# A change to a kernel

A Trainium2 kernel in Tile for eight cores. Each change is traced through the code before it is run; then its result is given, and at the end why.

## The inputs

From the reference program:

~~~python
D_MODEL = 1024
BATCH = 1
SEQ = 512
DEPTH = 1
CHUNK = 64
MIX_WIDTH = D_MODEL
A_HEADS = 8
A_KV_HEADS = 2
A_HEAD_DIM = 64
A_WIDTH = A_HEADS * A_HEAD_DIM
WINDOW = 128
WINDOW_CHUNKS = max(1, round(WINDOW / CHUNK))
B_HEADS = 4
B_KEY_DIM = 128
B_VAL_DIM = 128
B_WIDTH = B_HEADS * B_VAL_DIM
ROPE_BASE = 10000.0
GN_EPS = 1e-5
REL_BUCKETS = 32
REL_MAX_DIST = 128
N_GROUPS = 4
EXPERTS_PER_GROUP = 4
N_EXPERTS = N_GROUPS * EXPERTS_PER_GROUP
TOP_K_IN_GROUP = 2
D_EXPERT = 512
RMS_EPS = 1e-6
IN_SPLITS = [A_WIDTH, A_KV_HEADS * A_HEAD_DIM, A_KV_HEADS * A_HEAD_DIM,
             B_HEADS * B_KEY_DIM, B_HEADS * B_KEY_DIM, B_WIDTH, B_WIDTH]
IN_COLS = sum(IN_SPLITS)
kernel_name = "hymba_swa_sink_retention_hier_moe"
_drawn_inputs = setup_float32
def setup_float32(seed: int = 0) -> dict:
    key = jax.random.key(0)
    ks = jax.random.split(key, 17)
    f = jnp.float32
    nrm = lambda k, shape, s: jax.random.normal(k, shape, f) * s
    return {
        "x": nrm(ks[0], (BATCH, SEQ, D_MODEL), 1.0),
        "norm1_g": 1.0 + nrm(ks[1], (DEPTH, D_MODEL), 0.01),
        "w_in": nrm(ks[2], (DEPTH, D_MODEL, IN_COLS), D_MODEL ** -0.5),
        "attn_sinks": nrm(ks[3], (DEPTH, A_HEADS), 0.5),
        "rel_bias": nrm(ks[4], (REL_BUCKETS, A_HEADS), 0.5),
        "ret_gn_g": 1.0 + nrm(ks[5], (DEPTH, B_WIDTH), 0.01),
        "w_out": nrm(ks[6], (DEPTH, MIX_WIDTH, D_MODEL), MIX_WIDTH ** -0.5),
        "norm2_g": 1.0 + nrm(ks[7], (DEPTH, D_MODEL), 0.01),
        "router_group_w": nrm(ks[8], (DEPTH, D_MODEL, N_GROUPS), D_MODEL ** -0.5),
        "router_group_b": nrm(ks[9], (DEPTH, N_GROUPS), 0.01),
        "router_expert_w": nrm(ks[10], (DEPTH, D_MODEL, N_EXPERTS), D_MODEL ** -0.5),
        "router_expert_b": nrm(ks[11], (DEPTH, N_EXPERTS), 0.01),
        "w_gate": nrm(ks[12], (DEPTH, N_EXPERTS, D_MODEL, D_EXPERT), D_MODEL ** -0.5),
        "w_up": nrm(ks[13], (DEPTH, N_EXPERTS, D_MODEL, D_EXPERT), D_MODEL ** -0.5),
        "w_down": nrm(ks[14], (DEPTH, N_EXPERTS, D_EXPERT, D_MODEL), D_EXPERT ** -0.5),
        "final_norm_g": 1.0 + nrm(ks[15], (D_MODEL,), 0.01),
    }
def setup_float32(seed=0):
    import zlib
    import numpy as np
    out = dict(_drawn_inputs(seed))
    spreads = {}
    factors = {'norm1_g': 3.044,
     'attn_sinks': 64.0,
     'ret_gn_g': 5.344,
     'norm2_g': 4.455,
     'router_group_b': 36.768,
     'router_expert_b': 16.765,
     'final_norm_g': 32.846}
    for name, (base, spread) in spreads.items():
        noise = np.random.default_rng([zlib.crc32(name.encode()), seed]).standard_normal(out[name].shape)
        drawn = base * np.exp(spread * noise) if base else spread * noise
        out[name] = __import__('jax').numpy.asarray(drawn.astype(out[name].dtype))
    for name, factor in factors.items():
        out[name] = (out[name] * factor).astype(out[name].dtype)
    return out
def setup_inputs():
    return {k: jnp.asarray(v).astype(jnp.bfloat16) for k, v in setup_float32(0).items()}
~~~

## The kernel

This version passes the check below. Parts that the changes do not touch are left out, as marked.

~~~python
import math
import numpy as np
from concourse import mybir
import concourse.bass as bass
F32 = mybir.dt.float32
BF = mybir.dt.bfloat16
I32 = mybir.dt.int32
ALU = mybir.AluOpType
ACT = mybir.ActivationFunctionType
AX = mybir.AxisListType
CORES = ("core_a", "core_b", "hbm")
CAP = 96
G8 = [list(range(8))]
def input_shard_spec():
    return {
        "w_gate": (None, CORES, None, None),
        "w_up": (None, CORES, None, None),
        "w_down": (None, CORES, None, None),
    }
def _bucket(rel):
    n = np.abs(rel)
    large = 8 + (
        np.log(np.maximum(n, 1).astype(np.float32) / np.float32(8))
        / np.float32(math.log(16))
        * np.float32(8)
    ).astype(np.int32)
    large = np.minimum(large, 15)
    return np.where(rel > 0, 16, 0) + np.where(n < 8, n, large)
# ... lines 29 to 73 left out
    cb = np.zeros((128, 4 * 128 + 256), np.float32)
# ... lines 75 to 82 left out
def kernel(tc, ins, outs):
    nc = tc.nc
    pid = nc.partition_id()
    T = {k: nc.inline_tensor(v, name="tab_" + k) for k, v in _tables().items()}
    scr = nc.dram_tensor("bias_scratch", [8 * 319], BF, kind="Internal")
# ... lines 88 to 90 left out
    V, S, P, PE = nc.vector, nc.scalar, nc.gpsimd, nc.tensor
    from contextlib import ExitStack
    with ExitStack() as es:
        cp = es.enter_context(tc.sbuf_pool(name="cp", bufs=1))
        wp = es.enter_context(tc.sbuf_pool(name="wp", bufs=2))
        def T1(shape, dt, name, tag=None):
            return cp.tile(shape, dt, name=name, tag=tag or name)
        def after(inst, other, sync=False):
            kind = mybir.DependencyClass.Sync if sync else mybir.DependencyClass.NoSync
            name = other if isinstance(other, str) else other.ins.name
            tc.add_manual_dep(inst.ins, name, mybir.DependencyInfo(kind, mybir.DependencyReason.DATA), reason="order")
        half = pid % 2
        duo = pid // 2
        def pinned(eng):
            last = [None]
            class Pin:
                def __getattr__(self, op):
                    f = getattr(eng, op)
                    def call(*args, **kw):
                        inst = f(*args, **kw)
                        if last[0] is not None:
                            after(inst, last[0])
                        last[0] = inst
                        return inst
                    return call
            return Pin()
        PE, V, S, P = pinned(nc.tensor), pinned(nc.vector), pinned(nc.scalar), pinned(nc.gpsimd)
        ij = T1([128, 256], BF, "ij")
        xt = T1([128, 3, 1024], BF, "xt", "s0")
        g8 = T1([16, 128], BF, "g8")
        oh = T1([32, 319], BF, "oh")
        rb = T1([32, 8], BF, "rb")
        nc.sync.dma_start(out=xt[:, 1, :], in_=x[bass.ds(256 * half, 128), :])
        nc.sync.dma_start(out=xt[0:64, 0, :], in_=x[bass.ds(192 * half, 64), :])
        nc.scalar.dma_start(out=rb[:], in_=ins["rel_bias"][:, :])
        nc.scalar.dma_start(out=oh[:], in_=T["onehot"][:, :])
        nc.scalar.dma_start(out=ij[:], in_=T["ij"][:, :])
        nc.scalar.dma_start(out=g8[0:8], in_=ins["norm1_g"][0].rearrange("(k p) -> k p", p=128))
        nc.scalar.dma_start(out=g8[8:16], in_=ins["norm2_g"][0].rearrange("(k p) -> k p", p=128))
        nc.sync.dma_start(out=xt[:, 2, :], in_=x[bass.ds(256 * half + 128, 128), :])
        win = T1([128, 8, 832], BF, "win", "s3")
        wv = w_in.rearrange("(k p) c -> p k c", p=128)
        def load_win(src, dst, n):
            return nc.sync.dma_start(out=win[:, :, dst : dst + n], in_=wv[:, :, bass.ds(src, n)])
        rot = T1([128, 2, 2, 256], F32, "rot")
        def load_rot(g):
            nc.sync.dma_start(
                out=rot[:, :, g, :], in_=T["rot"][bass.ds(pid, 1), :, :, g : g + 1, :].rearrange("o p t g c -> (o p) t (g c)")
            )
        load_win(1280 + 128 * duo, 0, 128)
# ... lines 141 to 150 left out
        ident = c32[:, 0:128]
# ... lines 152 to 155 left out
        dec = T1([128, 128], F32, "dec")
        nc.gpsimd.dma_start(out=dec[:], in_=T["dec"][bass.ds(duo, 1)].rearrange("o m n -> (o m) n"))
        gnb = T1([128, 128], BF, "gnb")
        nc.gpsimd.dma_start(out=gnb[:], in_=ins["ret_gn_g"][0:1, bass.ds(128 * duo, 128)].partition_broadcast(128))
        amask = T1([128, 2, 192], BF, "amask")
        nc.gpsimd.dma_start(out=amask[:], in_=T["amask"][bass.ds(half, 1)].rearrange("o p t c -> (o p) t c"))
        identb = ij[:, 0:128]
        mhalf = T1([128, 4], F32, "mhalf")
        V.memset(mhalf[:], -0.5)
        def rsqrt(o, i, eps):
            V.tensor_scalar(o, i, eps, None, ALU.add)
            return P.tensor_tensor(o, o, mhalf[0 : o.shape[0], 0 : o.shape[1]], ALU.pow)
        fp_ctx = tc.psum_pool(name="fp", bufs=4)
        fp = fp_ctx.__enter__()
        pj_ctx = tc.psum_pool(name="pjp", bufs=4)
        pjp = pj_ctx.__enter__()
        def PS(shape, name, dt=F32):
            return fp.tile(shape, dt, name=name, tag="a")
        def PJ(name):
            return pjp.tile([128, 512], F32, name=name, tag="pj")
        zt = T1([128, 512], BF, "zt")
        V.memset(zt[:], 0.0)
        ones = T1([128, 128], F32, "ones")
        P.memset(ones[:], 1.0)
        wps = PS([128, 512], "wps")
        def idle(n):
            for _ in range(n):
                PE.matmul(wps[:], lhsT=zt[:, 0:128], rhs=zt[:], start=True, stop=True)
        idle(5)
        g12 = T1([128, 16], F32, "g12")
        gps = PS([128, 16], "gps", BF)
        PE.transpose(gps[:], g8[:], identb[0:16, 0:16])
        V.tensor_scalar(g12[:], gps[:], 32.0, None, ALU.mult)
        idle(1)
        rbd = T1([32, 2], BF, "rbd")
        P.tensor_copy(rbd[:], rb[:, bass.ds(2 * duo, 2)])
        fps = PS([2, 319], "fps")
        PE.matmul(fps[:], lhsT=rbd[:], rhs=oh[:], start=True, stop=True)
        fsb = T1([2, 319], BF, "fsb")
        S.activation(fsb[:], fps[:], ACT.Copy, scale=8.0)
        hk = T1([128, 2, 192], BF, "hk")
        for h in range(2):
            f = fsb[h : h + 1, :]
            nc.gpsimd.dma_start(out=hk[:, h, :], in_=bass.AP(f.tensor, f.offset, [list(f.ap[0]), [1, 128], [1, 192]]))
        ssq = T1([128, 3], F32, "ssq")
        rs1 = T1([128, 3], F32, "rs1")
        g1, g2 = g12[:, 0:8], g12[:, 8:16]
        junk = wp.tile([128, 1024], BF, name="junk")
        V.scalar_tensor_tensor(junk[:], xt[:, 1, :], 1.0, xt[:, 1, :], ALU.mult, ALU.mult, accum_out=ssq[:, 1:2])
        junk = wp.tile([128, 1024], BF, name="junk")
        S.activation(junk[:], xt[:, 2, :], ACT.Square, accum_out=ssq[:, 2:3])
        xh = T1([128, 8, 320], BF, "xh", "s1")
        xl = T1([128, 8, 320], BF, "xl", "s2")
        toks = (slice(0, 64), slice(64, 192), slice(192, 320))
        pk = [PJ("pk0"), PJ("pk1")]
        def part(out, t, k, c0, c1):
            for n, src in enumerate((xh, xl)):
                PE.matmul(out, lhsT=src[:, k, toks[t]], rhs=win[:, k, c0:c1], start=k == 0 and n == 0, stop=k == 7 and n == 1)
        def proj(out, t, c0, c1):
            for k in range(8):
                part(out, t, k, c0, c1)
        def turned(k):
            tp = PS([128, 320], "tp")
            ks_ = slice(128 * k, 128 * k + 128)
            PE.matmul(tp[:, 64:192], lhsT=xt[:, 1, ks_], rhs=identb, start=True, stop=True)
            PE.matmul(tp[:, 0:64], lhsT=xt[0:64, 0, ks_], rhs=identb[0:64, 0:64], start=True, stop=True)
            PE.matmul(tp[:, 192:320], lhsT=xt[:, 2, ks_], rhs=identb, start=True, stop=True)
            S.activation(xh[:, k, :], tp[:], ACT.Copy, scale=g1[:, k : k + 1])
            V.scalar_tensor_tensor(xl[:, k, :], tp[:], g1[:, k : k + 1], xh[:, k, :], ALU.mult, ALU.subtract)
        for k in range(3):
            turned(k)
        rsqrt(rs1[:, 1:3], ssq[:, 1:3], 1024e-6)
        idle(2)
        for k in range(8):
            if k + 3 < 8:
                turned(k + 3)
            for t in range(2):
                part(pk[t][:, 0:128], t + 1, k, 0, 128)
        junk = wp.tile([128, 1024], BF, name="junk")
        S.activation(junk[0:64], xt[0:64, 0, :], ACT.Square, accum_out=ssq[0:64, 0:1])
        dg = T1([128, 320], F32, "dg")
        for t in range(2):
            P.tensor_scalar(dg[:, toks[t + 1]], identb, rs1[:, t + 1 : t + 2], None, ALU.mult)
        snd = T1([128, 2, 2, 128], F32, "snd")
        vt = T1([128, 2, 128], F32, "vt")
        rk = T1([128, 2, 128], F32, "rk")
# ... lines 242 to 247 left out
        def rotate(dst, src, r, tab):
            ta = wp.tile([128, 128], F32, name="ta")
            tb = wp.tile([128, 128], F32, name="tb")
            V.scalar_tensor_tensor(ta[:], src, r, tab[:, 0:128], ALU.mult, ALU.mult)
            V.scalar_tensor_tensor(tb[:, 0:64], src[:, 64:128], r, tab[:, 128:192], ALU.mult, ALU.mult)
            V.scalar_tensor_tensor(tb[:, 64:128], src[:, 0:64], r, tab[:, 192:256], ALU.mult, ALU.mult)
            V.tensor_tensor(dst, ta[:], tb[:], ALU.add)
        for t in range(2):
            r = rs1[:, t + 1 : t + 2]
            rotate(rk[:, t, :], pk[t][:, 0:128], r, rot[:, t, 0, :])
            pv = PJ("pv")
            proj(pv[:, 0:128], t + 1, 128, 256)
            S.activation(vt[:, t, :], pv[:, 0:128], ACT.Copy, scale=r)
        rsqrt(rs1[0:64, 0:1], ssq[0:64, 0:1], 1024e-6)
        P.tensor_scalar(dg[0:64, toks[0]], identb[0:64, 0:64], rs1[0:64, 0:1], None, ALU.mult)
        lst = PS([128, 128], "lst")
        for t in range(2):
            PE.matmul(lst[:], lhsT=rk[:, t, :], rhs=vt[:, t, :], start=t == 0, stop=t == 1)
        lsum = T1([128, 128], F32, "lsum")
        V.tensor_copy(lsum[:], lst[:])
        lst0 = PS([128, 128], "lst0")
        PE.matmul(lst0[:], lhsT=rk[:, 0, :], rhs=vt[:, 0, :], start=True, stop=True)
        l0g = T1([128, 128], F32, "l0g")
        S.activation(l0g[:], lst0[:], ACT.Copy, scale=col[:, 1:2])
        S.copy(win[:, :, 576:640], win[:, :, 512:576])
        rall = T1([128, 8, 128], F32, "rall", "s4")
        ag = tc.collective(replica_groups=G8, shared_outs=[rall[:]], sems=1)
        cc = ag.__enter__()
        inc = cc.remote_dma_broadcast_einops(rall[:], lsum[:], remote_sem=cc.sems[0], repeat="R p f -> S p R f")
        trig_state = cc.last_trigger.ins.name
        cc.wait_inc(cc.sems[0], inc, acquire=[rall[:]])
        ag.__exit__(None, None, None)
        after(load_gb, trig_state, True)
        for t in range(2):
            pq = PJ("pq")
            proj(pq[:, 0:128], t + 1, 256, 384)
            rotate(rq[:, t, :], pq[:, 0:128], rs1[:, t + 1 : t + 2], rot[:, t, 1, :])
        hm = T1([128, 2, 2, 192], BF, "hm")
        for t in range(2):
            P.tensor_tensor(hm[:, t], hk[:], amask[:, t, :].unsqueeze(1).to_broadcast([128, 2, 192]), ALU.add)
        nsink = T1([128, 2], F32, "nsink")
        P.tensor_scalar(nsink[:], sinkb[:], -1.0, None, ALU.mult)
        gn = T1([128, 128], F32, "gn")
        P.tensor_scalar(gn[:], gnb[:], 0.5, None, ALU.mult)
        rh = T1([128, 2], F32, "rh")
        P.tensor_scalar(rh[:], rs1[:, 1:3], 0.5, None, ALU.mult)
# ... lines 294 to 297 left out
        rr_ready = P.tensor_tensor(rr[:, 1, :], l0g[:], rr[:, 0, :], ALU.add)
        def to_T(dst, src):
            tt = PS([128, 128], "tt")
            PE.transpose(tt[:], src, ident)
            S.copy(dst, tt[:])
# ... lines 303 to 321 left out
        sds, zbs, sms, pts, vgs = [], [], [], [], []
        def att_scores(t):
            c = slice(128 * t, 128 * t + 128)
            sa = [PS([128, 192], f"sa{h}") for h in range(2)]
            for h in range(2):
                PE.matmul(sa[h][:], lhsT=ij[:, 128:256], rhs=hm[:, t, h], start=True, stop=False)
            for h in range(2):
                hp_ = slice(64 * h, 64 * h + 64)
                PE.matmul(sa[h][:], lhsT=aqT[hp_, c], rhs=akT[hp_, 128 * t : 128 * t + 192], start=False, stop=True)
            return sa
        def ret_scores(t):
            sp_ = PJ("sps")[:, 0:128]
            PE.matmul(sp_, lhsT=kT[:, t, :], rhs=qT[:, t, :], start=True, stop=True)
            sd = T1([128, 128], F32, f"sd{t}")
            V.tensor_tensor(sd[:], sp_, dec[:], ALU.mult)
            sds.append(sd)
        def softmax(t, sa):
            sm = T1([128, 16], F32, f"sm{t}")
            for h in range(2):
                V.tensor_reduce(sm[:, h : h + 1], sa[h][:], AX.X, ALU.max)
            V.scalar_tensor_tensor(sm[:, 2:4], sm[:, 0:2], -0.125, nsink[:], ALU.mult, ALU.min)
            for h in range(2):
                S.activation(ptl[t][:, h, 64:256], sa[h][:], ACT.Exp, bias=sm[:, 2 + h : 3 + h], scale=0.125, accum_out=sm[:, 4 + h : 5 + h])
            V.tensor_tensor(sm[:, 6:8], sm[:, 2:4], nsink[:], ALU.subtract)
            S.activation(sm[:, 8:10], sm[:, 6:8], ACT.Exp)
            sms.append(sm)
        def probs(t):
            k0 = 64 if t == 0 else 0
            kk = 128 - k0
            sm = sms[t]
            pT = PS([128, 2, 2, 128], "pT")
            for h in range(2):
                PE.transpose(pT[0:kk, 0, h, :], ptl[t][:, h, k0:128], ident)
                PE.transpose(pT[:, 1, h, :], ptl[t][:, h, 128:256], ident)
            pTs = T1([128, 2, 2, 128], F32, f"pTs{t}")
            S.copy(pTs[0:kk, 0], pT[0:kk, 0])
            V.tensor_copy(pTs[:, 1], pT[:, 1])
            V.tensor_tensor(sm[:, 10:12], sm[:, 4:6], sm[:, 8:10], ALU.add)
            V.reciprocal(sm[:, 12:14], sm[:, 10:12])
            pts.append(pTs)
        def val_gate(t):
            vg = PJ("vg")
            proj(vg[:, 0:192], t + 1, 640, 832)
            vgs.append(vg)
            V.tensor_scalar(va[:, t + 1, :], vg[:, 0:64], rs1[:, t + 1 : t + 2], None, ALU.mult)
        sts = []
        def ret_out(t):
            o_ps = PJ("ops")[:, 0:128]
            PE.matmul(o_ps, lhsT=sds[t][:], rhs=vt[:, t, :], start=True, stop=False)
            PE.matmul(o_ps, lhsT=qT[:, t, :], rhs=rr[:, t, :], start=False, stop=True)
            o_sb = T1([128, 128], F32, f"o{t}")
            S.copy(o_sb[:], o_ps)
            st = T1([128, 12], F32, f"st{t}")
            V.bn_stats(st[:, 0:6], o_ps)
            V.bn_aggr(st[:, 6:8], st[:, 0:6])
            rsqrt(st[:, 8:9], st[:, 7:8], 1e-5)
            sts.append((o_sb, st))
        def ret_norm(t):
            o_sb, st = sts[t]
            gr = T1([128, 128], F32, f"gr{t}")
            S.activation(gr[:], gn[:], ACT.Copy, scale=st[:, 8:9])
            zb = T1([128, 128], F32, f"zb{t}")
            V.scalar_tensor_tensor(zb[:], o_sb[:], st[:, 6:7], gr[:], ALU.subtract, ALU.mult)
            zbs.append(zb)
        def ret_gate(t):
            th = wp.tile([128, 128], F32, name="th")
            S.activation(th[:], vgs[t][:, 64:192], ACT.Tanh, scale=rh[:, t : t + 1])
            gt = wp.tile([128, 128], F32, name="gt")
            V.scalar_tensor_tensor(gt[:], vgs[t][:, 64:192], rs1[:, t + 1 : t + 2], zbs[t][:], ALU.mult, ALU.mult)
            V.scalar_tensor_tensor(snd[:, 1, t, :], th[:], 1.0, gt[:], ALU.add, ALU.mult)
        def att_out(t):
            ya = PS([128, 2, 64], "ya")
            kk = 128 if t else 64
            for h in range(2):
                PE.matmul(ya[:, h, :], lhsT=pts[t][0:kk, 0, h, :], rhs=va[0:kk, t, :], start=True, stop=False)
                PE.matmul(ya[:, h, :], lhsT=pts[t][:, 1, h, :], rhs=va[:, t + 1, :], start=False, stop=True)
            for h in range(2):
                S.activation(snd[:, 0, t, 64 * h : 64 * h + 64], ya[:, h, :], ACT.Copy, scale=sms[t][:, 12 + h : 13 + h])
        ret_scores(0)
        ret_scores(1)
        sa = att_scores(0)
        softmax(0, sa)
        sa = att_scores(1)
        vh = PJ("vh")
        proj(vh[0:64, 0:64], 0, 640, 704)
        softmax(1, sa)
        V.tensor_scalar(va[0:64, 0, :], vh[0:64, 0:64], rs1[0:64, 0:1], None, ALU.mult)
        val_gate(0)
        ret_out(0)
        ret_out(1)
        probs(0)
        ret_norm(0)
        ret_norm(1)
        ret_gate(0)
        val_gate(1)
        probs(1)
        ret_gate(1)
        att_out(0)
        att_out(1)
        pj_ctx.__exit__(None, None, None)
        fp_ctx.__exit__(None, None, None)
        ps = es.enter_context(tc.psum_pool(name="ps", bufs=4, reuse_waits="tile"))
        pb = es.enter_context(tc.psum_pool(name="pb", bufs=2, reuse_waits="tile"))
        rcv = T1([128, 2, 2, 128], F32, "rcv")
        pieces = [(lambda y: y[:, 1]), (lambda y: y[:, 0, 0]), (lambda y: y[:, 0, 1])]
        with tc.collective(replica_groups=G8, shared_outs=[rcv[:]], sems=3) as cc:
            incs = []
            for sem, pc in zip(cc.sems, pieces):
                f = "t f" if pc is pieces[0] else "f"
                incs.append(cc.remote_dma_broadcast_einops(
                    pc(rcv), pc(snd), remote_sem=sem, rearrange=f"R (S b) {f} -> S (R b) {f}", sizes={"b": 16}
                ))
            trig_mix = cc.last_trigger.ins.name
            for sem, pc, inc in zip(cc.sems, pieces, incs):
                cc.wait_inc(sem, inc, acquire=[pc(rcv)])
        xo = T1([64, 1024], BF, "xo")
        for t in range(2):
            for hf in range(2):
                p0 = 32 * t + 16 * hf
                nc.sync.dma_start(out=xo[p0 : p0 + 16, :], in_=x[bass.ds(256 * hf + 128 * t + 16 * pid, 16), :])
        rwb = T1([128, 8, 20], BF, "rwb")
        nc.sync.dma_start(out=rwb[:, :, 0:4], in_=ins["router_group_w"][0].rearrange("(k p) e -> p k e", p=128))
        nc.sync.dma_start(out=rwb[:, :, 4:20], in_=ins["router_expert_w"][0].rearrange("(k p) e -> p k e", p=128))
        rbb = T1([64, 20], BF, "rbb")
        nc.sync.dma_start(out=rbb[:, 0:4], in_=ins["router_group_b"][0:1, :].partition_broadcast(64))
        nc.sync.dma_start(out=rbb[:, 4:20], in_=ins["router_expert_b"][0:1, :].partition_broadcast(64))
        cb = T1([128, 768], BF, "cb")
        nc.sync.dma_start(out=cb[:], in_=T["cb"][:, :])
        gfb = T1([64, 1024], BF, "gfb")
        nc.sync.dma_start(out=gfb[:], in_=ins["final_norm_g"].rearrange("(o d) -> o d", o=1).partition_broadcast(64))
        late = []
        def later(out, in_):
            late.append(nc.sync.dma_start(out=out, in_=in_))
        wo = T1([128, 8, 1024], BF, "wo")
        wov = ins["w_out"][0].rearrange("(k p) d -> p k d", p=128)
        for k in range(0, 8, 2):
            later(wo[:, k : k + 2], wov[:, k : k + 2])
        wg = T1([128, 2, 8, 512], BF, "wg")
        wu = T1([128, 2, 8, 512], BF, "wu")
        wd = T1([128, 2, 4, 1024], BF, "wd")
        for e in range(2):
            for w, src, n in ((wg, "w_gate", 4), (wu, "w_up", 4), (wd, "w_down", 2)):
                v = ins[src][0, e].rearrange("(k p) f -> p k f", p=128)
                for q in range(2):
                    later(w[:, e, n * q : n * q + n], v[:, n * q : n * q + n])
        rw = T1([128, 8, 20], F32, "rw")
        P.tensor_tensor(rw[:], rwb[:], g2.unsqueeze(2).to_broadcast([128, 8, 20]), ALU.mult)
        rbias = T1([64, 20], F32, "rbias")
        P.tensor_copy(rbias[:], rbb[:])
        mm = T1([128, 8, 2, 64], BF, "mm")
        mT = pb.tile([128, 2, 2, 4, 64], F32, name="mT", tag="pj")
        def mixed(b):
            src = mT[:, b, :, 0:2, :].rearrange("p t j (i c) -> p t (j i) c", i=2)
            for t in range(2):
                PE.transpose(mT[:, b, t, 0:2, :].rearrange("p j c -> p (j c)"), rcv[:, b, t, :], ident)
            hi = mm[:, 4 * b : 4 * b + 4, 0].rearrange("p k (t c) -> p t k c", t=2)
            lo = mm[:, 4 * b : 4 * b + 4, 1].rearrange("p k (t c) -> p t k c", t=2)
            for t in range(2):
                S.copy(hi[:, t], src[:, t])
                V.tensor_tensor(lo[:, t], src[:, t], hi[:, t], ALU.subtract)
        x1T = T1([128, 8, 64], F32, "x1T")
        x1g = T1([128, 8, 64], BF, "x1g", "rk")
        sq = T1([128, 8, 64], BF, "sq", "rq")
        xlo = T1([128, 8, 64], F32, "xlo", "pTs1")
        lgss = pb.tile([64, 2, 512], F32, name="lgss", tag="pj")
        lg_ps, ss_ps = lgss[:, 0, 0:20], lgss[:, 1, 0:1]
        pay = T1([64, 1024], BF, "pay", "pTs0")
        x1p = [ps.tile([128, 2, 2, 64], F32, name=f"x1p{g}", tag="a") for g in range(4)]
        def opened(g):
            PE.matmul(x1p[g][:].rearrange("p a b c -> p (a b c)"), lhsT=zt[:, 0:128], rhs=zt[:, 0:256], start=True, stop=False)
        def col_of(g, dd):
            return slice(128 * (2 * g + dd), 128 * (2 * g + dd) + 128)
        for _ in range(6):
            PE.matmul(x1p[0][:].rearrange("p a b c -> p (a b c)"), lhsT=zt[:, 0:128], rhs=zt[:, 0:256], start=True, stop=True)
        for g in range(4):
            opened(g)
            for dd in range(2):
                PE.matmul(x1p[g][:, dd, 0], lhsT=xo[:, col_of(g, dd)], rhs=identb[0:64, 0:64], start=False, stop=False)
        mixed(1)
        for g in range(4):
            for dd in range(2):
                for kk in range(4, 8):
                    PE.matmul(x1p[g][:, dd], lhsT=wo[:, kk, col_of(g, dd)], rhs=mm[:, kk], start=False, stop=False)
        mixed(0)
        for g in range(4):
            for dd in range(2):
                for kk in range(4):
                    PE.matmul(x1p[g][:, dd], lhsT=wo[:, kk, col_of(g, dd)], rhs=mm[:, kk], start=False, stop=dd == 1 and kk == 3)
            ds_ = slice(2 * g, 2 * g + 2)
            S.copy(xlo[:, ds_], x1p[g][:, :, 1])
            V.tensor_tensor(x1T[:, ds_], x1p[g][:, :, 0], xlo[:, ds_], ALU.add)
            V.tensor_tensor(x1g[:, ds_], x1T[:, ds_], g2[:, ds_].unsqueeze(2).to_broadcast([128, 2, 64]), ALU.mult)
            last_sq = S.activation(sq[:, ds_], x1T[:, ds_], ACT.Square)
        ptps = [ps.tile([64, 512], BF, name=f"ptp{hf}", tag="a") for hf in range(2)]
        for g in range(4):
            for d in range(2 * g, 2 * g + 2):
                c = 128 * (d % 4)
                PE.transpose(ptps[g // 2][:, c : c + 128], x1g[:, d, :], identb)
            for d in range(2 * g, 2 * g + 2):
                last_ss = PE.matmul(ss_ps, lhsT=sq[:, d, :], rhs=cb[:, 256:257], start=d == 0, stop=d == 7)
            for d in range(2 * g, 2 * g + 2):
                PE.matmul(lg_ps, lhsT=x1T[:, d, :], rhs=rw[:, d, :], start=d == 0, stop=d == 7)
        PE, V, S, P = nc.tensor, nc.vector, nc.scalar, nc.gpsimd
        def warm(n, behind, lhsT=None):
            w = ps.tile([128, 512], F32, name="warm", tag="a")
            lhsT = identb if lhsT is None else lhsT
            for _ in range(n):
                i = PE.matmul(w[0 : lhsT.shape[1], :], lhsT=lhsT, rhs=cb[0 : lhsT.shape[0], 0:512], start=True, stop=True)
                if behind is not None:
                    after(i, behind)
        rt = T1([64, 16], F32, "rt")
        rsqrt(rt[:, 1:2], ss_ps, 1024e-6)
        for hf in range(2):
            after(S.copy(pay[:, 512 * hf : 512 * hf + 512], ptps[hf][:]), last_sq)
        al = T1([128, 2, 4, 512], BF, "al", "s2")
        al2 = T1([128, 4, 20], F32, "al2")
        pay2 = T1([64, 20], F32, "pay2")
        P.memset(pay2[:], 0.0)
        ag = tc.collective(replica_groups=G8, shared_outs=[al[:], al2[:]], sems=3)
        cc = ag.__enter__()
        for hf in range(2):
            inc0 = cc.remote_dma_broadcast_einops(
                al[:, hf], pay[:, 512 * hf : 512 * hf + 512], remote_sem=cc.sems[hf], repeat="R (a b) c -> S (R b) a c", sizes={"b": 16}
            )
        trig_x1 = cc.last_trigger.ins.name
        lg = T1([64, 20], F32, "lg")
        V.scalar_tensor_tensor(lg[:], lg_ps, rt[:, 1:2], rbias[:], ALU.mult, ALU.add)
# ... lines 549 to 572 left out
        )
        for hf in range(2):
            cc.wait_inc(cc.sems[hf], inc0, acquire=[al[:, hf]])
        cc.wait_inc(cc.sems[2], inc1, acquire=[al2[:]])
        ag.__exit__(None, None, None)
        for i, d in enumerate(late):
            dep = rr_ready if i < 5 else trig_mix if i < 12 else trig_x1
            after(d, dep, True)
        S.activation(rt[:, 9:10], ex[:, 0:1], ACT.Silu)
        x1t = pb.tile([64, 1024], F32, name="x1t", tag="pj")
        for d in range(8):
            i = PE.transpose(x1t[:, 128 * d : 128 * d + 128], x1T[:, d, :], ident)
            after(i, last_ss)
        x1b = T1([64, 1024], BF, "x1b", "pt0")
        S.copy(x1b[:], x1t[:])
        gf = T1([64, 1024], F32, "gf", "rot")
        after(S.activation(gf[:], gfb[:], ACT.Copy, scale=32.0), last_sq)
        warm(8, i, pay[:, 896:1024])
        mk = T1([128, 4, 2], BF, "mk")
        V.tensor_scalar(mk[:], al2[:, :, bass.ds(2 * pid, 2)], 0.0, None, ALU.is_gt)
        cw = T1([128, 4, 2], F32, "cw")
        P.tensor_copy(cw[:], al2[:, :, bass.ds(2 * pid, 2)])
        pos_ps = ps.tile([128, 4, 2], F32, name="posps", tag="a")
        PE.matmul(pos_ps[:], lhsT=cb[:, 128:256], rhs=mk[:], start=True, stop=False)
# ... lines 597 to 604 left out
        Y = T1([128, 2, 4, 512], BF, "Y", "s0")
        mk16 = T1([128, 4, 16], BF, "mk16")
        P.tensor_scalar(mk16[:], al2[:, :, 0:16], 0.0, None, ALU.is_gt)
        cnt_ps = ps.tile([128, 16], F32, name="cntps", tag="a")
# ... lines 609 to 612 left out
        def hidden(base, C, pool):
            sel = pool.tile([128, 4, 2, C], BF, name="sel")
            selw = pool.tile([128, 4, 2, C], BF, name="selw")
            hg = pool.tile([128, 2, 8, C], BF, name="hg")
            sc = pool.tile([C, 2, 4, 128], BF, name="sc")
            if base:
                pmb = pool.tile([128, 4, 2], F32, name="pmb")
# ... lines 620 to 630 left out
            for e in range(2):
                for q in range(2):
                    hp = ps.tile([128, 4, C], F32, name="hp", tag="a")
# ... lines 634 to 643 left out
                gu = pb.tile([128, 2, 4, 128], F32, name="gu", tag="pj")
# ... lines 645 to 651 left out
                sg = pool.tile([128, 4, C], BF, name=f"sg{e}")
                S.activation(sg[:], gu[:, 0, :, 0:C], ACT.Silu)
                ac = pool.tile([128, 4, C], BF, name=f"ac{e}")
                V.tensor_tensor(ac[:], gu[:, 1, :, 0:C], sg[:], ALU.mult)
                acs.append(ac)
            scp = ps.tile([C, 2, 4, 128], BF, name="scp", tag="a")
# ... lines 658 to 662 left out
        def scatter(acs, sc, C, pool, dst, add):
            ys = pool.tile([C, 2, 2, 512], BF, name="ys")
            yps = [pb.tile([C, 2, 512], F32, name="yp", tag="pj") for e in range(2)]
            def down(e, h):
                for f in range(4):
                    PE.matmul(
                        yps[e][:, h, :], lhsT=acs[e][:, f, :], rhs=wd[:, e, f, 512 * h : 512 * h + 512], start=f == 0, stop=f == 3
                    )
                if e:
                    V.tensor_copy(ys[:, e, h], yps[e][:, h, :])
                else:
                    S.copy(ys[:, e, h], yps[e][:, h, :])
            down(0, 0)
            down(0, 1)
            for h in range(2):
                down(1, h)
                for s in range(4):
                    yo = ps.tile([128, 512], F32, name="yo", tag="a")
# ... lines 681 to 686 left out
                    else:
                        V.tensor_copy(dst[:, h, s], yo[:])
        def give_back(src, dst):
            with tc.collective(replica_groups=G8, shared_outs=[dst[:]], sems=2) as cc:
                for h in range(2):
                    inc = cc.remote_dma_broadcast_einops(
                        dst[:, h], src[:, h], remote_sem=cc.sems[h], rearrange="R (S b) a c -> S (R b) a c", sizes={"b": 16}
                    )
                for h in range(2):
                    cc.wait_inc(cc.sems[h], inc, acquire=[dst[:, h]])
        oa = T1([128, 2, 4, 512], BF, "oa", "s3")
        rf = T1([128, 4], F32, "rf")
        def final(parts):
# ... lines 700 to 703 left out
            zp = pb.tile([64, 2, 512], F32, name="zp", tag="pj")
# ... lines 705 to 745 left out
        with tc.If(nmax > CAP):
            Yov = T1([128, 2, 4, 512], BF, "Yov", "wo")
            with tc.sbuf_pool(name="mo", bufs=1) as mo:
                def block(b):
                    C = min(128, 512 - b)
                    scatter(*hidden(b, C, mo), C, mo, Yov, b > CAP)
                    if b + C < 512:
                        with tc.If(nmax > b + C):
                            block(b + C)
# ... lines 755 to 759 left out
~~~

## The check

Each version is built for the chip and then run in the instruction-level simulator with its race detector on. The run must end, and the outputs must be finite and agree with the reference within bounds. A version can fail by a data race, a semaphore race, a deadlock, NaN or inf, wrong values, a read of memory that it has not written, or a refusal by the build. The simulator fills memory that was never written with NaN and refuses most reads of bytes that still belong to an earlier tile. Tile gives a tile its slot at its first write; tiles of one tag take their slots in the order in which the code first writes them, while other ready work may be reordered; a deadlock over slots is found when the kernel is built.

## Change 1, to the kernel above

~~~diff
--- before.py
+++ after.py
@@ -117,16 +117,16 @@
         PE, V, S, P = pinned(nc.tensor), pinned(nc.vector), pinned(nc.scalar), pinned(nc.gpsimd)
         ij = T1([128, 256], BF, "ij")
         xt = T1([128, 3, 1024], BF, "xt", "s0")
-        g8 = T1([16, 128], BF, "g8")
+        g8 = [T1([8, 128], BF, f"g8{i}") for i in range(2)]
         oh = T1([32, 319], BF, "oh")
         rb = T1([32, 8], BF, "rb")
         nc.sync.dma_start(out=xt[:, 1, :], in_=x[bass.ds(256 * half, 128), :])
         nc.sync.dma_start(out=xt[0:64, 0, :], in_=x[bass.ds(192 * half, 64), :])
+        nc.scalar.dma_start(out=ij[:], in_=T["ij"][:, :])
+        for i, name in enumerate(("norm1_g", "norm2_g")):
+            nc.scalar.dma_start(out=g8[i][:], in_=ins[name][0].rearrange("(k p) -> k p", p=128))
+        nc.scalar.dma_start(out=oh[:], in_=T["onehot"][:, :])
         nc.scalar.dma_start(out=rb[:], in_=ins["rel_bias"][:, :])
-        nc.scalar.dma_start(out=oh[:], in_=T["onehot"][:, :])
-        nc.scalar.dma_start(out=ij[:], in_=T["ij"][:, :])
-        nc.scalar.dma_start(out=g8[0:8], in_=ins["norm1_g"][0].rearrange("(k p) -> k p", p=128))
-        nc.scalar.dma_start(out=g8[8:16], in_=ins["norm2_g"][0].rearrange("(k p) -> k p", p=128))
         nc.sync.dma_start(out=xt[:, 2, :], in_=x[bass.ds(256 * half + 128, 128), :])
         win = T1([128, 8, 832], BF, "win", "s3")
         wv = w_in.rearrange("(k p) c -> p k c", p=128)
@@ -165,6 +165,9 @@
         def rsqrt(o, i, eps):
             V.tensor_scalar(o, i, eps, None, ALU.add)
             return P.tensor_tensor(o, o, mhalf[0 : o.shape[0], 0 : o.shape[1]], ALU.pow)
+        def prsqrt(o, i, eps):
+            P.tensor_scalar(o, i, eps, None, ALU.add)
+            return P.tensor_tensor(o, o, mhalf[0 : o.shape[0], 0 : o.shape[1]], ALU.pow)
         fp_ctx = tc.psum_pool(name="fp", bufs=4)
         fp = fp_ctx.__enter__()
         pj_ctx = tc.psum_pool(name="pjp", bufs=4)
@@ -181,12 +184,13 @@
         def idle(n):
             for _ in range(n):
                 PE.matmul(wps[:], lhsT=zt[:, 0:128], rhs=zt[:], start=True, stop=True)
-        idle(5)
+        idle(4)
         g12 = T1([128, 16], F32, "g12")
-        gps = PS([128, 16], "gps", BF)
-        PE.transpose(gps[:], g8[:], identb[0:16, 0:16])
-        V.tensor_scalar(g12[:], gps[:], 32.0, None, ALU.mult)
-        idle(1)
+        gps = PS([128, 2, 8], "gps", BF)
+        for i in range(2):
+            PE.transpose(gps[:, i], g8[i][:], identb[0:8, 0:8])
+        V.tensor_scalar(g12[:], gps[:].rearrange("p i k -> p (i k)"), 32.0, None, ALU.mult)
+        idle(4)
         rbd = T1([32, 2], BF, "rbd")
         P.tensor_copy(rbd[:], rb[:, bass.ds(2 * duo, 2)])
         fps = PS([2, 319], "fps")
@@ -203,7 +207,7 @@
         junk = wp.tile([128, 1024], BF, name="junk")
         V.scalar_tensor_tensor(junk[:], xt[:, 1, :], 1.0, xt[:, 1, :], ALU.mult, ALU.mult, accum_out=ssq[:, 1:2])
         junk = wp.tile([128, 1024], BF, name="junk")
-        S.activation(junk[:], xt[:, 2, :], ACT.Square, accum_out=ssq[:, 2:3])
+        V.scalar_tensor_tensor(junk[:], xt[:, 2, :], 1.0, xt[:, 2, :], ALU.mult, ALU.mult, accum_out=ssq[:, 2:3])
         xh = T1([128, 8, 320], BF, "xh", "s1")
         xl = T1([128, 8, 320], BF, "xl", "s2")
         toks = (slice(0, 64), slice(64, 192), slice(192, 320))
@@ -224,8 +228,8 @@
             V.scalar_tensor_tensor(xl[:, k, :], tp[:], g1[:, k : k + 1], xh[:, k, :], ALU.mult, ALU.subtract)
         for k in range(3):
             turned(k)
-        rsqrt(rs1[:, 1:3], ssq[:, 1:3], 1024e-6)
-        idle(2)
+        prsqrt(rs1[:, 1:3], ssq[:, 1:3], 1024e-6)
+        idle(1)
         for k in range(8):
             if k + 3 < 8:
                 turned(k + 3)
@@ -258,7 +262,7 @@
             pv = PJ("pv")
             proj(pv[:, 0:128], t + 1, 128, 256)
             S.activation(vt[:, t, :], pv[:, 0:128], ACT.Copy, scale=r)
-        rsqrt(rs1[0:64, 0:1], ssq[0:64, 0:1], 1024e-6)
+        prsqrt(rs1[0:64, 0:1], ssq[0:64, 0:1], 1024e-6)
         P.tensor_scalar(dg[0:64, toks[0]], identb[0:64, 0:64], rs1[0:64, 0:1], None, ALU.mult)
         lst = PS([128, 128], "lst")
         for t in range(2):
@@ -278,6 +282,13 @@
         cc.wait_inc(cc.sems[0], inc, acquire=[rall[:]])
         ag.__exit__(None, None, None)
         after(load_gb, trig_state, True)
+        def gated(**kw):
+            after(nc.sync.dma_start(**kw), trig_state, True)
+        xo = T1([64, 1024], BF, "xo")
+        for t in range(2):
+            for hf in range(2):
+                p0 = 32 * t + 16 * hf
+                gated(out=xo[p0 : p0 + 16, :], in_=x[bass.ds(256 * hf + 128 * t + 16 * pid, 16), :])
         for t in range(2):
             pq = PJ("pq")
             proj(pq[:, 0:128], t + 1, 256, 384)
@@ -369,26 +380,20 @@
             o_ps = PJ("ops")[:, 0:128]
             PE.matmul(o_ps, lhsT=sds[t][:], rhs=vt[:, t, :], start=True, stop=False)
             PE.matmul(o_ps, lhsT=qT[:, t, :], rhs=rr[:, t, :], start=False, stop=True)
-            o_sb = T1([128, 128], F32, f"o{t}")
-            S.copy(o_sb[:], o_ps)
             st = T1([128, 12], F32, f"st{t}")
             V.bn_stats(st[:, 0:6], o_ps)
             V.bn_aggr(st[:, 6:8], st[:, 0:6])
-            rsqrt(st[:, 8:9], st[:, 7:8], 1e-5)
-            sts.append((o_sb, st))
-        def ret_norm(t):
-            o_sb, st = sts[t]
-            gr = T1([128, 128], F32, f"gr{t}")
-            S.activation(gr[:], gn[:], ACT.Copy, scale=st[:, 8:9])
-            zb = T1([128, 128], F32, f"zb{t}")
-            V.scalar_tensor_tensor(zb[:], o_sb[:], st[:, 6:7], gr[:], ALU.subtract, ALU.mult)
-            zbs.append(zb)
+            prsqrt(st[:, 8:9], st[:, 7:8], 1e-5)
+            sts.append((o_ps, st))
         def ret_gate(t):
+            o_ps, st = sts[t]
             th = wp.tile([128, 128], F32, name="th")
             S.activation(th[:], vgs[t][:, 64:192], ACT.Tanh, scale=rh[:, t : t + 1])
             gt = wp.tile([128, 128], F32, name="gt")
-            V.scalar_tensor_tensor(gt[:], vgs[t][:, 64:192], rs1[:, t + 1 : t + 2], zbs[t][:], ALU.mult, ALU.mult)
-            V.scalar_tensor_tensor(snd[:, 1, t, :], th[:], 1.0, gt[:], ALU.add, ALU.mult)
+            V.scalar_tensor_tensor(gt[:], vgs[t][:, 64:192], rs1[:, t + 1 : t + 2], gn[:], ALU.mult, ALU.mult)
+            V.scalar_tensor_tensor(th[:], th[:], 1.0, gt[:], ALU.add, ALU.mult)
+            V.scalar_tensor_tensor(gt[:], o_ps, st[:, 6:7], th[:], ALU.subtract, ALU.mult)
+            S.activation(snd[:, 1, t, :], gt[:], ACT.Copy, scale=st[:, 8:9])
         def att_out(t):
             ya = PS([128, 2, 64], "ya")
             kk = 128 if t else 64
@@ -399,29 +404,34 @@
                 S.activation(snd[:, 0, t, 64 * h : 64 * h + 64], ya[:, h, :], ACT.Copy, scale=sms[t][:, 12 + h : 13 + h])
         ret_scores(0)
         ret_scores(1)
-        sa = att_scores(0)
-        softmax(0, sa)
-        sa = att_scores(1)
+        sa = [att_scores(t) for t in range(2)]
+        softmax(0, sa[0])
+        ret_out(0)
+        ret_out(1)
+        softmax(1, sa[1])
         vh = PJ("vh")
         proj(vh[0:64, 0:64], 0, 640, 704)
-        softmax(1, sa)
         V.tensor_scalar(va[0:64, 0, :], vh[0:64, 0:64], rs1[0:64, 0:1], None, ALU.mult)
         val_gate(0)
-        ret_out(0)
-        ret_out(1)
         probs(0)
-        ret_norm(0)
-        ret_norm(1)
-        ret_gate(0)
         val_gate(1)
         probs(1)
+        ret_gate(0)
         ret_gate(1)
         att_out(0)
+        x1p = []
+        def opened(g):
+            x1p.append(PJ("x1p"))
+            p = x1p[g][:, 0:128].rearrange("p (d c) -> p d c", d=2)
+            PE.matmul(x1p[g][:, 0:128], lhsT=zt[:, 0:128], rhs=zt[:, 0:128], start=True, stop=False)
+            for dd in range(2):
+                PE.matmul(p[:, dd], lhsT=xo[:, col_of(g, dd)], rhs=identb[0:64, 0:64], start=False, stop=False)
+        def col_of(g, dd):
+            return slice(128 * (2 * g + dd), 128 * (2 * g + dd) + 128)
+        for g in range(3):
+            opened(g)
         att_out(1)
-        pj_ctx.__exit__(None, None, None)
-        fp_ctx.__exit__(None, None, None)
-        ps = es.enter_context(tc.psum_pool(name="ps", bufs=4, reuse_waits="tile"))
-        pb = es.enter_context(tc.psum_pool(name="pb", bufs=2, reuse_waits="tile"))
+        opened(3)
         rcv = T1([128, 2, 2, 128], F32, "rcv")
         pieces = [(lambda y: y[:, 1]), (lambda y: y[:, 0, 0]), (lambda y: y[:, 0, 1])]
         with tc.collective(replica_groups=G8, shared_outs=[rcv[:]], sems=3) as cc:
@@ -434,21 +444,16 @@
             trig_mix = cc.last_trigger.ins.name
             for sem, pc, inc in zip(cc.sems, pieces, incs):
                 cc.wait_inc(sem, inc, acquire=[pc(rcv)])
-        xo = T1([64, 1024], BF, "xo")
-        for t in range(2):
-            for hf in range(2):
-                p0 = 32 * t + 16 * hf
-                nc.sync.dma_start(out=xo[p0 : p0 + 16, :], in_=x[bass.ds(256 * hf + 128 * t + 16 * pid, 16), :])
         rwb = T1([128, 8, 20], BF, "rwb")
-        nc.sync.dma_start(out=rwb[:, :, 0:4], in_=ins["router_group_w"][0].rearrange("(k p) e -> p k e", p=128))
-        nc.sync.dma_start(out=rwb[:, :, 4:20], in_=ins["router_expert_w"][0].rearrange("(k p) e -> p k e", p=128))
+        gated(out=rwb[:, :, 0:4], in_=ins["router_group_w"][0].rearrange("(k p) e -> p k e", p=128))
+        gated(out=rwb[:, :, 4:20], in_=ins["router_expert_w"][0].rearrange("(k p) e -> p k e", p=128))
         rbb = T1([64, 20], BF, "rbb")
-        nc.sync.dma_start(out=rbb[:, 0:4], in_=ins["router_group_b"][0:1, :].partition_broadcast(64))
-        nc.sync.dma_start(out=rbb[:, 4:20], in_=ins["router_expert_b"][0:1, :].partition_broadcast(64))
+        gated(out=rbb[:, 0:4], in_=ins["router_group_b"][0:1, :].partition_broadcast(64))
+        gated(out=rbb[:, 4:20], in_=ins["router_expert_b"][0:1, :].partition_broadcast(64))
         cb = T1([128, 768], BF, "cb")
-        nc.sync.dma_start(out=cb[:], in_=T["cb"][:, :])
+        gated(out=cb[:], in_=T["cb"][:, :])
         gfb = T1([64, 1024], BF, "gfb")
-        nc.sync.dma_start(out=gfb[:], in_=ins["final_norm_g"].rearrange("(o d) -> o d", o=1).partition_broadcast(64))
+        gated(out=gfb[:], in_=ins["final_norm_g"].rearrange("(o d) -> o d", o=1).partition_broadcast(64))
         late = []
         def later(out, in_):
             late.append(nc.sync.dma_start(out=out, in_=in_))
@@ -469,11 +474,12 @@
         rbias = T1([64, 20], F32, "rbias")
         P.tensor_copy(rbias[:], rbb[:])
         mm = T1([128, 8, 2, 64], BF, "mm")
-        mT = pb.tile([128, 2, 2, 4, 64], F32, name="mT", tag="pj")
-        def mixed(b):
-            src = mT[:, b, :, 0:2, :].rearrange("p t j (i c) -> p t (j i) c", i=2)
+        mT = [PS([128, 2, 128], "mT") for _ in range(2)]
+        def turn_mixed(b):
             for t in range(2):
-                PE.transpose(mT[:, b, t, 0:2, :].rearrange("p j c -> p (j c)"), rcv[:, b, t, :], ident)
+                PE.transpose(mT[b][:, t, :], rcv[:, b, t, :], ident)
+        def split_mixed(b):
+            src = mT[b][:].rearrange("p t (j c) -> p t j c", c=32)
             hi = mm[:, 4 * b : 4 * b + 4, 0].rearrange("p k (t c) -> p t k c", t=2)
             lo = mm[:, 4 * b : 4 * b + 4, 1].rearrange("p k (t c) -> p t k c", t=2)
             for t in range(2):
@@ -482,37 +488,31 @@
         x1T = T1([128, 8, 64], F32, "x1T")
         x1g = T1([128, 8, 64], BF, "x1g", "rk")
         sq = T1([128, 8, 64], BF, "sq", "rq")
-        xlo = T1([128, 8, 64], F32, "xlo", "pTs1")
-        lgss = pb.tile([64, 2, 512], F32, name="lgss", tag="pj")
-        lg_ps, ss_ps = lgss[:, 0, 0:20], lgss[:, 1, 0:1]
         pay = T1([64, 1024], BF, "pay", "pTs0")
-        x1p = [ps.tile([128, 2, 2, 64], F32, name=f"x1p{g}", tag="a") for g in range(4)]
-        def opened(g):
-            PE.matmul(x1p[g][:].rearrange("p a b c -> p (a b c)"), lhsT=zt[:, 0:128], rhs=zt[:, 0:256], start=True, stop=False)
-        def col_of(g, dd):
-            return slice(128 * (2 * g + dd), 128 * (2 * g + dd) + 128)
-        for _ in range(6):
-            PE.matmul(x1p[0][:].rearrange("p a b c -> p (a b c)"), lhsT=zt[:, 0:128], rhs=zt[:, 0:256], start=True, stop=True)
+        def mixed_by(g, b):
+            p = x1p[g][:, 0:128].rearrange("p (d c) -> p d c", d=2)
+            for dd in range(2):
+                for kk in range(4 * b, 4 * b + 4):
+                    for n in range(2):
+                        PE.matmul(
+                            p[:, dd], lhsT=wo[:, kk, col_of(g, dd)], rhs=mm[:, kk, n], start=False,
+                            stop=b == 0 and dd == 1 and kk == 3 and n == 1,
+                        )
+        turn_mixed(1)
+        split_mixed(1)
+        turn_mixed(0)
         for g in range(4):
-            opened(g)
-            for dd in range(2):
-                PE.matmul(x1p[g][:, dd, 0], lhsT=xo[:, col_of(g, dd)], rhs=identb[0:64, 0:64], start=False, stop=False)
-        mixed(1)
+            mixed_by(g, 1)
+        split_mixed(0)
         for g in range(4):
-            for dd in range(2):
-                for kk in range(4, 8):
-                    PE.matmul(x1p[g][:, dd], lhsT=wo[:, kk, col_of(g, dd)], rhs=mm[:, kk], start=False, stop=False)
-        mixed(0)
-        for g in range(4):
-            for dd in range(2):
-                for kk in range(4):
-                    PE.matmul(x1p[g][:, dd], lhsT=wo[:, kk, col_of(g, dd)], rhs=mm[:, kk], start=False, stop=dd == 1 and kk == 3)
+            mixed_by(g, 0)
             ds_ = slice(2 * g, 2 * g + 2)
-            S.copy(xlo[:, ds_], x1p[g][:, :, 1])
-            V.tensor_tensor(x1T[:, ds_], x1p[g][:, :, 0], xlo[:, ds_], ALU.add)
-            V.tensor_tensor(x1g[:, ds_], x1T[:, ds_], g2[:, ds_].unsqueeze(2).to_broadcast([128, 2, 64]), ALU.mult)
-            last_sq = S.activation(sq[:, ds_], x1T[:, ds_], ACT.Square)
-        ptps = [ps.tile([64, 512], BF, name=f"ptp{hf}", tag="a") for hf in range(2)]
+            p = x1p[g][:, 0:128].rearrange("p (d c) -> p d c", d=2)
+            V.tensor_tensor(x1g[:, ds_], p, g2[:, ds_].unsqueeze(2).to_broadcast([128, 2, 64]), ALU.mult)
+            last_sq = S.activation(sq[:, ds_], p, ACT.Square)
+            V.tensor_copy(x1T[:, ds_], p)
+        lg_ps, ss_ps = PS([64, 20], "lgps")[:], PS([64, 1], "ssps")[:]
+        ptps = [PS([64, 512], f"ptp{hf}", BF) for hf in range(2)]
         for g in range(4):
             for d in range(2 * g, 2 * g + 2):
                 c = 128 * (d % 4)
@@ -520,7 +520,11 @@
             for d in range(2 * g, 2 * g + 2):
                 last_ss = PE.matmul(ss_ps, lhsT=sq[:, d, :], rhs=cb[:, 256:257], start=d == 0, stop=d == 7)
             for d in range(2 * g, 2 * g + 2):
-                PE.matmul(lg_ps, lhsT=x1T[:, d, :], rhs=rw[:, d, :], start=d == 0, stop=d == 7)
+                last_lg = PE.matmul(lg_ps, lhsT=x1T[:, d, :], rhs=rw[:, d, :], start=d == 0, stop=d == 7)
+        pj_ctx.__exit__(None, None, None)
+        fp_ctx.__exit__(None, None, None)
+        ps = es.enter_context(tc.psum_pool(name="ps", bufs=4, reuse_waits="tile"))
+        pb = es.enter_context(tc.psum_pool(name="pb", bufs=2, reuse_waits="tile"))
         PE, V, S, P = nc.tensor, nc.vector, nc.scalar, nc.gpsimd
         def warm(n, behind, lhsT=None):
             w = ps.tile([128, 512], F32, name="warm", tag="a")
@@ -532,7 +536,9 @@
         rt = T1([64, 16], F32, "rt")
         rsqrt(rt[:, 1:2], ss_ps, 1024e-6)
         for hf in range(2):
-            after(S.copy(pay[:, 512 * hf : 512 * hf + 512], ptps[hf][:]), last_sq)
+            i = (S.copy if hf else V.tensor_copy)(pay[:, 512 * hf : 512 * hf + 512], ptps[hf][:])
+            if hf:
+                after(i, last_sq)
         al = T1([128, 2, 4, 512], BF, "al", "s2")
         al2 = T1([128, 4, 20], F32, "al2")
         pay2 = T1([64, 20], F32, "pay2")
@@ -576,13 +582,13 @@
         cc.wait_inc(cc.sems[2], inc1, acquire=[al2[:]])
         ag.__exit__(None, None, None)
         for i, d in enumerate(late):
-            dep = rr_ready if i < 5 else trig_mix if i < 12 else trig_x1
+            dep = rr_ready if i < 7 else trig_mix if i < 12 else trig_x1
             after(d, dep, True)
         S.activation(rt[:, 9:10], ex[:, 0:1], ACT.Silu)
         x1t = pb.tile([64, 1024], F32, name="x1t", tag="pj")
         for d in range(8):
             i = PE.transpose(x1t[:, 128 * d : 128 * d + 128], x1T[:, d, :], ident)
-            after(i, last_ss)
+            after(i, last_lg)
         x1b = T1([64, 1024], BF, "x1b", "pt0")
         S.copy(x1b[:], x1t[:])
         gf = T1([64, 1024], F32, "gf", "rot")
~~~

### Trace

1. Hunks in the diff's order:
- `g8` becomes two [8,128] tiles, and the loads are reordered on `nc.scalar`.
- `prsqrt` is added, wholly on `P`.
- `gps` becomes [128,2,8] BF with two transposes; idle counts change.
- The square of `xt[:, 2, :]` moves from S to V.
- Two `rsqrt(rs1...)` calls become `prsqrt`.
- `gated` is added; the `xo` load moves up behind `trig_state`.
- `ret_out`/`ret_gate` keep `o_ps` in PSUM; `ret_norm`, `o_sb`, `gr` and `zb` go.
- Call order changes: all four `sa` tiles are live together, and `ret_out` comes earlier.
- `x1p` moves to tag "pj" and opens around `att_out(1)`; the pool exits move down.
- `rwb`, `rbb`, `cb`, `gfb` loads are gated.
- `mT` becomes two tiles of tag "a"; hi and lo accumulate in one column range; `xlo` goes.
- `lg_ps`, `ss_ps`, `ptps` move to `fp`; the pools close after the loop.
- Half of the `pay` copy goes to V; `late` indices 5 and 6 move to `rr_ready`; the `x1t` edge moves to `last_lg`.

2. `g8` and `gps`. `PE.transpose(gps[:, i], g8[i][:], identb[0:8, 0:8])` turns [8,128] into [128,8], at byte 0 and byte 16 of the row. The Trainium skill's PSUM page says a 2-byte transpose writes pairs as 4-byte words. Is any pair misaligned? Eight elements from a 4-byte boundary give four aligned words each. The second transpose clears bits but not data. The flattening `p (i k)` gives columns 0:8 from `norm1_g` and 8:16 from `norm2_g`, which `g1, g2` expect. Closed.

3. `prsqrt`. Does `P` ever meet PSUM? Its inputs are `ssq[:, 1:3]`, `ssq[0:64, 0:1]` and `st[:, 7:8]`, all SBUF. The one statistic in PSUM, `ss_ps`, still uses `rsqrt`, whose first step is on V. The producers are V's two `accum_out` columns, S's `ssq[0:64, 0:1]` and `bn_aggr`, each tracked through its tile. The moved square writes `ssq[:, 2:3]` before its reader. `junk` has two slots and three tiles; the third waits for the first V write.

4. Early "a" slots. `wps`, `gps`, `fps`, `tp0` fill four. `tp1` and `tp2` take the slots freed by `g12` and `fsb`. `idle(1)` then still writes the live `wps`. No reader waits behind a later PE instruction.

5. `xo` and gating. `gated` adds a Sync edge from `trig_state`, a string already set when it is defined. Can the gate hold back what the trigger needs? The trigger needs `lsum`, hence `win[:, :, 0:256]` and `xt`; those loads are outside `gated`. `xo` keeps rows `32 * t + 16 * hf` = 0, 16, 32, 48 of 16 each, so all 64 rows are written before `opened` reads them. No cycle follows.

6. Four `sa` tiles. `sa0[0]`, `sa0[1]`, `sa1[0]`, `sa1[1]` take all four "a" slots. Would PE wait on itself? After them PE issues `ret_out` and projections, which use "pj". The next "a" tile is `pT` of `probs(0)`, freed by the exps of `softmax(0)`, which need only `sa[0]`. `pT1` needs another freed slot, and `softmax(1)` needs only `sa[1]`. V order is `softmax(0)`, `bn_stats` of both, `softmax(1)`; `bn_stats` needs `rr`, which comes from the first collective and P. Lines 303 to 321 are partly unseen, so tiles named only there are not judged.

7. "pj" slots by first write: `sps0`, `sps1`, `ops0`, `ops1`. V's product with `dec` frees the first two; `vh` and `vg0` take them. `vg1` takes `vh`'s after `va[0:64, 0, :]`. Now `ops0`, `ops1`, `vg0`, `vg1` are live. PE goes on with `probs(1)`, `att_out(0)`, then three `opened`. Do `ret_gate(0)` and `ret_gate(1)` depend on PE work past `opened(0)`? They read `vgs`, `o_ps`, `st`, `gn`, `rh` and `rs1`, all produced before. In S order they precede `att_out(0)`'s activations and follow `probs(1)`'s copy. All four slots come free, and `opened(3)` takes the last.

8. Values of `ret_gate`. `gt` = v·r·gn; `th` = (tanh+1)·gt; `gt` = (o − mean)·th; `snd` = gt·rstd. This equals the old product in another order. Each V instruction has one PSUM tensor (`vgs` or `o_ps`) beside an SBUF one. `th` and `gt` rewrite whole tiles at equal addresses, and the two slots of `wp` serve t = 0 and 1.

9. `x1p` accumulation. The opening matmul writes zeros to columns 0:128 with `start=True`. Next, `xo` adds into `p[:, dd]` of 64 columns. `mixed_by(g, 1)` adds kk 4..7 for n = 0 and 1; `mixed_by(g, 0)` adds kk 0..3. Does another start clear this bank? Each g owns a bank, and the only `start=True` is the opening one. The skill's PSUM page says a matmul without `first_mm` adds where the bit is set, which holds for all 128 columns. Hi plus lo now sum in fp32, equal to the former `xlo` addition.

10. `mT`. Columns `(j c)` with c = 32 give j = 0..3, matching the old `(j i)` order. `mT[1]` is written first and `mT[0]` second, with slots given at first write; `ya0` and `ya1` are freed by S. `turn_mixed(0)` on PE waits for other `rcv` pieces, whose sends need nothing later on PE. Then `x1g`, `sq` and `x1T` cover `ds_` 0:2 up to 6:8 before their readers. S and V both read `p`; same-bank ordering is generated from the tile accesses.

11. The last four "a" tiles by first write: `ptp0`, `ss_ps`, `lg_ps`, then `ptp1` at g = 2. The four earlier holders, `ya` and `mT`, are released by S and V without further PE work. `ss_ps` and `lg_ps` have separate banks, so interleaved groups do not clear each other. `ptps` holds 512 BF columns in 1 KiB.

12. Pool exits. `fp_ctx.__exit__` now precedes `rsqrt(rt[:, 1:2], ss_ps, 1024e-6)`, the `lg_ps` read and the `ptps` copies. Could `ps` or `pb` overwrite those banks? Tile releases depend on all accessors and are generated after tracing, so the later readers would count. The printed lines do not show whether the builder rejects an access after its pool closes. These readers need no new PSUM tile in the printed lines, so waiting for them closes no visible cycle. This stays the open risk, as G or H.

13. Remaining edges. `pay` halves are disjoint. `late` 5 and 6 are `wg` q = 1 and `wu` q = 0, in private tags. `last_lg` is an earlier PE instruction than `x1t`'s transposes. Removing `o`, `gr` and `zb` frees more than the added 8-row tile takes.

14. Weighing: no certain fault was found. The riskiest access is the read of `ss_ps`, `lg_ps` and `ptps` after the pools close, closed by release after all accessors. Slot order, accumulation and values trace through, so a pass is forecast, with doubt on that access.

Verdict before the run: it passes the check (chance of passing: 68 in 100).

### Result

The version passed the check.

## Why change 1 passed

A near version read memory that it had not written, or went out of bounds:

~~~text
concourse.bass_interp.WorkerFailure: Worker process crashed during simulation: 1 (exit code 1), 2 (exit code 1), 3 (exit code 1), 4 (exit code 1), 5 (exit code 1), 6 (exit code 1), 7 (exit code 1), 8 (exit code 1)
Worker 1 raised RuntimeError: Attempt to read data for sbuf tensor xo_614 (id: 75) accessed memory that's uninitialized
(The other workers' errors are in this exception's `raised`, and on stderr.)
~~~

From that version to this one:

~~~diff
--- before.py
+++ after.py
@@ -283,4 +283,11 @@
         ag.__exit__(None, None, None)
         after(load_gb, trig_state, True)
+        def gated(**kw):
+            after(nc.sync.dma_start(**kw), trig_state, True)
+        xo = T1([64, 1024], BF, "xo")
+        for t in range(2):
+            for hf in range(2):
+                p0 = 32 * t + 16 * hf
+                gated(out=xo[p0 : p0 + 16, :], in_=x[bass.ds(256 * hf + 128 * t + 16 * pid, 16), :])
         for t in range(2):
             pq = PJ("pq")
@@ -413,5 +420,4 @@
         ret_gate(1)
         att_out(0)
-        xo = T1([64, 1024], BF, "xo")
         x1p = []
         def opened(g):
@@ -439,10 +445,4 @@
             for sem, pc, inc in zip(cc.sems, pieces, incs):
                 cc.wait_inc(sem, inc, acquire=[pc(rcv)])
-        def gated(**kw):
-            after(nc.sync.dma_start(**kw), trig_state, True)
-        for t in range(2):
-            for hf in range(2):
-                p0 = 32 * t + 16 * hf
-                gated(out=xo[p0 : p0 + 16, :], in_=x[bass.ds(256 * hf + 128 * t + 16 * pid, 16), :])
         rwb = T1([128, 8, 20], BF, "rwb")
         gated(out=rwb[:, :, 0:4], in_=ins["router_group_w"][0].rearrange("(k p) e -> p k e", p=128))
~~~

The easiest place to break is the early read of `xo`. In the kernel before the change, `xo` was loaded after the mix collective and read in a later loop. The change moves that read into `opened(g)`, called three times before `att_out(1)` and once after it, ahead of the `rcv` collective:

`PE.matmul(p[:, dd], lhsT=xo[:, col_of(g, dd)], ...)`

Tile draws read-after-write edges in the order the code issues accesses, so the writes must stand above that read. Here they do: `gated(out=xo[p0 : p0 + 16, :], ...)` runs right after `after(load_gb, trig_state, True)`. Its `p0` values 0, 16, 32 and 48, at 16 rows each, cover all 64 rows, and the matmul waits for them.

The near version kept those same four loads below the `rcv` collective, after all four `opened` calls. Its message names that tile: `Attempt to read data for sbuf tensor xo_614 (id: 75) accessed memory that's uninitialized`. The message does not name the reader; the `opened` matmul is the likely one, as it is the only reader of `xo` printed.

The gate closes no visible cycle: `trig_state` belongs to the earlier state collective, which does not need `xo`. The rule comes from the check's statement and the message: here, the bytes of `xo` must be written before the `opened` matmul reads them.

On a chip. No chip run of this version is shown, and a pass in the simulator leaves that open.

The trace in hindsight. The forecast was right. Step 5 decided it: four loads fill rows 0 to 63 of `xo` before `opened` reads them.

Step 8 is false in "Each V instruction has one PSUM tensor". Of the three V instructions in `ret_gate`, the first reads `vgs` and the third reads `o_ps`, but the middle one, on `th` and `gt`, reads no PSUM. The limit of one still holds.

Step 12's doubt is settled for this build and simulator: the reads of `ss_ps`, `lg_ps` and `ptps` after `fp_ctx.__exit__` are accepted. Step 6 left tiles in the omitted lines unjudged.

To carry over. When a consumer is moved earlier, as with the residual matmul on `xo`, check that every load filling its operand is also issued above the new read and covers all rows, and that any gate on the load does not wait on that consumer.
